# A change to a kernel

A Trainium2 kernel in Tile for eight cores. Each change is traced through the code before it is run; then its result is given, and at the end why.

## The inputs

From the reference program:

~~~python
D_MODEL = 1024
BATCH = 1
SEQ = 1024
DEPTH = 2
CHUNK = 64
N_MIXERS = 4
Q_BLOCK = 128
EPS = 1e-6
GMLP_CHUNK = 128
GMLP_WIDTH = 1024
GMLP_GROUPS = 8
GMLP_GROUP_DIM = GMLP_WIDTH // GMLP_GROUPS
DIFF_HEADS = 8
DIFF_HEAD_DIM = 64
DIFF_V_DIM = 2 * DIFF_HEAD_DIM
FOX_HEADS = 16
FOX_HEAD_DIM = 64
RNN_WIDTH = 1280
RNN_BLOCKS = 16
RNN_BLOCK_DIM = RNN_WIDTH // RNN_BLOCKS
RNN_CONV = 4
RGLRU_C = 8.0
D_FF = 2816
FFN_CONV = 3
REL_BUCKETS = 32
REL_MAX_DIST = 128
N_A = (DEPTH - 0 + N_MIXERS - 1) // N_MIXERS
N_B = (DEPTH - 1 + N_MIXERS - 1) // N_MIXERS
N_C = (DEPTH - 2 + N_MIXERS - 1) // N_MIXERS
N_D = (DEPTH - 3 + N_MIXERS - 1) // N_MIXERS
kernel_name = "hybrid_chunk_causal_interleaved_trunk"
~~~

The reference program's inputs, by name, type and shape, before any split over the cores:

~~~text
x: bfloat16 [1, 1024, 1024]
norm_g: bfloat16 [2, 4, 1024]
ffn_w_up: bfloat16 [2, 1024, 5632]
ffn_conv_w: bfloat16 [2, 3, 5632]
ffn_conv_b: bfloat16 [2, 5632]
ffn_w_down: bfloat16 [2, 2816, 1024]
rel_bias: bfloat16 [32, 8]
a_w_in: bfloat16 [1, 1024, 2048]
a_ln_g: bfloat16 [1, 1024]
a_ln_b: bfloat16 [1, 1024]
a_w_s: bfloat16 [1, 8, 128, 128]
a_b_s: bfloat16 [1, 8, 128]
a_w_out: bfloat16 [1, 1024, 1024]
b_w_in: bfloat16 [1, 1024, 3072]
b_lam: bfloat16 [1, 4, 64]
b_sub_g: bfloat16 [1, 128]
b_w_out: bfloat16 [1, 1024, 1024]
c_w_in: bfloat16 [0, 1024, 3088]
c_b_f: bfloat16 [0, 16]
c_w_out: bfloat16 [0, 1024, 1024]
d_w_in: bfloat16 [0, 1024, 2560]
d_conv_w: bfloat16 [0, 4, 1280]
d_conv_b: bfloat16 [0, 1280]
d_w_r: bfloat16 [0, 16, 80, 80]
d_b_r: bfloat16 [0, 1280]
d_w_i: bfloat16 [0, 16, 80, 80]
d_b_i: bfloat16 [0, 1280]
d_lam: bfloat16 [0, 1280]
d_w_out: bfloat16 [0, 1280, 1024]
~~~

## The kernel

This version passes the check below. Lines that stand in the diff are not repeated here, as marked.

~~~python
import math
import numpy as np
import concourse.bass as bass
import concourse.tile as tile
from concourse import mybir
F32 = mybir.dt.float32
BF16 = mybir.dt.bfloat16
ALU = mybir.AluOpType
ACT = mybir.ActivationFunctionType
AX = mybir.AxisListType
D = 1024
S = 1024
P = 128
NC = 8
KD = D // P
FF = 2816
FS = FF // NC
FT = [(0, 128), (128, 128), (256, 96)]
TR = 16
TJ = 96 // TR
EPS = 1e-6
LAMBDA_INIT = 0.8 - 0.6 * math.exp(-0.3)
MASKED = -1.0e30
NQ = 4
QK = KD // NQ
QC = D // NQ
GROUPS = [list(range(NC))]
SHARD = ("core_a", "core_b", "hbm")
def input_shard_spec():
    return {
        "x": (None, SHARD, None),
        "rel_bias": (None, SHARD),
    }
def _bucket(rel):
    n = abs(rel)
    edges = [8, 12, 16, 23, 32, 46, 64, 91]
    b = n if n < 8 else 7 + sum(n >= e for e in edges)
    return b + (16 if rel > 0 else 0)
def _bias_table():
    m = np.zeros((32, 384), np.float32)
    for j in range(383):
        m[_bucket(j - 255), j] += 1.0
    m[15, :] -= 1.0
    return m
def kernel(tc: tile.TileContext, ins: dict, outs: list) -> None:
    nc = tc.nc
    out = outs[0]
    pid = nc.sync.partition_id()
# ... lines 49 to 60 stand in the diff
            if after is not None:
# ... lines 62 to 75 stand in the diff
        for k0 in range(0, KD, 2):
            load(w_in[:, k0:k0 + 2, D:], a_in[:, k0:k0 + 2, D:])
        lnr = sb.tile([1, 3, D], BF16, name="lnr", tag="c4k")
        load(lnr[:, 0, :], ins["a_ln_g"][:, :])
        load(lnr[:, 1, :], ins["a_ln_b"][:, :])
        load(lnr[:, 2, :], ins["a_b_s"].rearrange("o g p -> o (g p)"))
        wsp = sb.tile([P, 8, P], BF16, name="wsp", tag="c2ka")
        load(wsp[:], ins["a_w_s"][0].rearrange("g (i j) q -> (g i) j q", j=8))
        for k0 in range(0, KD, 2):
            load(w_in[:, k0:k0 + 2, :D], a_in[:, k0:k0 + 2, :D])
        a_out = ins["a_w_out"][0].rearrange("(k p) c -> p k c", p=P)
        for k0 in range(0, KD, 2):
            load(w0[:, 16 + k0:18 + k0, :], a_out[:, k0:k0 + 2, :])
        def load_gain(i, l, r, after=None):
            g = wk.tile([P, D], BF16, name=f"gb{i}", tag="gb")
            load(g[:], ins["norm_g"][l, r].partition_broadcast(P), after)
            return g
        def load_up(layer, after=None):
            w = sb.tile([P, KD, 2, FS], BF16, name=f"wup{layer}", tag="wup")
            for gu in (1, 0):
                load(
                    w[:, :, gu, :],
                    ins["ffn_w_up"][layer].rearrange("(k p) c -> p k c", p=P)[:, :, bass.ds(pid * FS + gu * FF, FS)],
                    after,
                )
            return w
        def load_down(layer, after=None):
            w = sb.tile([P, 16 + TJ, D], BF16, name=f"wdn{layer}", tag="wd")
            rows = ins["ffn_w_down"][layer].rearrange("(r f) c -> r f c", r=NC)
            for t, (f0, fn) in enumerate(FT[:2]):
                for r0 in range(0, NC, 2):
                    load(w[:, t * 8 + r0:t * 8 + r0 + 2, :], rows[r0:r0 + 2, f0:f0 + fn, :].rearrange("r f c -> f r c"), after)
            for r in range(NC):
                load(w[r * TR:(r + 1) * TR, 16:, :], rows[r, 256:FS, :].rearrange("(j p) c -> p j c", p=TR), after)
            return w
        ident = sb.tile([P, P], BF16, name="ident")
# ... lines 112 to 263 stand in the diff
            mine = []
# ... lines 265 to 271 stand in the diff
                nc.vector.tensor_tensor(
                    out=m[:], in0=tp[:], in1=gT[:, q * QK:(q + 1) * QK, row:row + 1].to_broadcast([P, QK, P]), op=ALU.mult
                )
                mine.append(m)
            with tc.collective(replica_groups=GROUPS, shared_outs=[p_[:] for p_ in parts], sems=NQ) as cc:
                for q in range(NQ):
                    inc = cc.remote_dma_broadcast_einops(
                        parts[q][:], mine[q][:], remote_sem=cc.sems[q], repeat="R p k f -> S p R k f"
                    )
                    cc.wait_inc(cc.sems[q], inc, acquire=[parts[q][:]])
            return parts
        def ffn(layer, parts, wup, windows):
            mine = [sb.tile([P, NC, P], BF16, name=f"hid{layer}_{t}", tag=f"hid{t}") for t in range(3)]
            got = [sb.tile([P, NC, P], BF16, name=f"got{layer}_{t}", tag=f"got{t}") for t in range(3)]
            accs = {}
            def up(t, gu, q, h2):
                f0, fn = FT[t]
                acc = accs[t, gu]
                for k in range(QK):
                    last = nc.tensor.matmul(
                        acc[0:fn, half(h2)], lhsT=wup[:, q * QK + k, gu, f0:f0 + fn], rhs=parts[q][:, h2 * 4:(h2 + 1) * 4, k, :],
                        start=q == 0 and k == 0, stop=q == NQ - 1 and k == QK - 1,
                    )
                return last
            def conv(t, gu, out):
                f0, fn = FT[t]
                acc = accs[t, gu]
# ... lines 299 to 305 stand in the diff
                        bias=cvT[0:fn, t, bcol:bcol + 1],
                    )
                    for j in (1, 2):
                        d0 = max(c0, j)
                        nc.vector.scalar_tensor_tensor(
                            out=(out if j == 2 else c)[0:fn, d0:c1], in0=acc[0:fn, d0 - j:c1 - j],
                            scalar=cvT[0:fn, t, col + 2 - j:col + 3 - j], in1=c[0:fn, d0:c1], op0=ALU.mult, op1=ALU.add,
                        )
                    if c0 == 0 and out is not c:
                        nc.vector.tensor_copy(out[0:fn, 0:2], c[0:fn, 0:2])
# ... lines 316 to 322 stand in the diff
                            for h2 in range(2):
                                mark = up(t, gu, q, h2)
                else:
                    for gu in (1, 0):
                        for h2 in range(2):
                            for q in range(NQ):
                                mark = up(t, gu, q, h2)
                windows(t, mark)
                cu = wk.tile([P, 1024], BF16, name="cu", tag="b2k", bufs=6)
                conv(t, 1, cu)
                gl = wk.tile([P, 1024], BF16, name="gl", tag="b2k", bufs=6)
                cg = wk.tile([P, 1024], BF16, name="cg", tag="b2k", bufs=6)
                cuts = conv(t, 0, cg)
                hid = mine[t][0:fn].rearrange("p r f -> p (r f)")
                for c0, c1 in zip(cuts, cuts[1:]):
                    nc.scalar.activation(gl[0:fn, c0:c1], cg[0:fn, c0:c1], ACT.Gelu_apprx_tanh)
                    nc.vector.tensor_tensor(out=hid[:, c0:c1], in0=gl[0:fn, c0:c1], in1=cu[0:fn, c0:c1], op=ALU.mult)
                dst = got[t][:, 0:TJ, :] if t == 2 else got[t][:]
                with tc.collective(replica_groups=GROUPS, shared_outs=[dst], sems=1) as cc:
                    (recv,) = cc.sems
                    inc = cc.remote_dma_broadcast_einops(
                        dst, mine[t][0:fn], remote_sem=recv,
                        rearrange="R (j p) S f -> S (R p) j f" if t == 2 else "R p S f -> S p R f",
                        sizes={"p": TR} if t == 2 else None,
# ... lines 347 to 367 stand in the diff
            if t == 0:
                late["wdn0"] = load_down(0, mark)
                gb.append(load_gain(1, 0, 3, mark))
            elif t == 2:
                w1 = sb.tile([P, 24, D], BF16, name="w1", tag="w48")
                late["wo"] = w1[:, 0:8, :]
                late["wqkv"] = w1[:].rearrange("p a b -> p (a b)")[:, 8 * D:11 * D].rearrange("p (k j c) -> p k j c", k=KD, j=3)
                for j in range(3):
                    load(
                        late["wqkv"][:, :, j, :],
                        ins["b_w_in"][0].rearrange("(k p) c -> p k c", p=P)[:, :, bass.ds(pid * P + j * D, P)], mark,
# ... lines 379 to 429 stand in the diff
        nc.gpsimd.memset(qz[64:128, 0, :], 0.0)
# ... lines 431 to 443 stand in the diff
        gb.append(load_gain(2, 1, 1, mark))
# ... lines 445 to 558 stand in the diff
            nc.vector.scalar_tensor_tensor(out=h4[q][:], in0=t4[:, sl], scalar=r1[:], in1=h3[:, sl], op0=ALU.mult, op1=ALU.add)
        final = [sb.tile([P, NC, QC], BF16, name=f"final{q}", tag=f"every{q}") for q in range(NQ)]
        with tc.collective(replica_groups=GROUPS, shared_outs=[f[:] for f in final], sems=NQ) as cc:
            for q in range(NQ):
                inc = cc.remote_dma_broadcast_einops(
                    final[q][:], h4[q][:], remote_sem=cc.sems[q], repeat="R p f -> S p R f"
                )
                cc.wait_inc(cc.sems[q], inc, acquire=[final[q][:]])
        for q in range(NQ):
            nc.sync.dma_start(
                out=out[0, :, q * QC:(q + 1) * QC].rearrange("(r p) d -> p r d", p=P), in_=final[q][:]
            )
~~~

## The check

Each version is built for the chip and then run in the instruction-level simulator with its race detector on. The run must end, and the outputs must be finite and agree with the reference within bounds. A version can fail by a data race, a semaphore race, a deadlock, NaN or inf, wrong values, a read of memory that it has not written, or a refusal by the build. The simulator fills memory that was never written with NaN and refuses most reads of bytes that still belong to an earlier tile. Tile gives a tile its slot at its first write; tiles of one tag take their slots in the order in which the code first writes them, while other ready work may be reordered; a deadlock over slots is found when the kernel is built.

## Change 1, to the kernel above

~~~diff
--- before.py
+++ after.py
@@ -49,12 +49,16 @@
     with (
         tc.sbuf_pool(name="sb", bufs=1) as sb,
         tc.sbuf_pool(name="wk", bufs=2) as wk,
-        tc.psum_pool(name="ps", bufs=3) as ps,
-        tc.psum_pool(name="pt", bufs=2) as pt,
+        tc.psum_pool(name="ps", bufs=1) as ps,
         tc.tile_pool(name="dr", bufs=1, space=bass.MemoryType.DRAM) as dr,
     ):
-        def big(name):
-            return ps.tile([P, 1024], F32, name=name, tag="big")
+        def bank(i, shape, dt, name):
+            return ps.tile(shape, dt, name=name, offset=i * 2048)
+        def half(h):
+            return slice(h * 512, (h + 1) * 512)
+        def small(name, n=1):
+            return wk.tile([P, n], F32, name=name)
+        NOSYNC = mybir.DependencyInfo(mybir.DependencyClass.NoSync, mybir.DependencyReason.DATA)
         SYNC = mybir.DependencyInfo(mybir.DependencyClass.Sync, mybir.DependencyReason.DATA)
         def load(out, in_, after=None, eng=None):
             i = (eng or nc.sync).dma_start(out=out, in_=in_)
@@ -62,14 +66,14 @@
                 tc.add_manual_dep(i.ins, after.ins.name, SYNC, reason="load window")
             return i
         x_sb = sb.tile([P, D], BF16, name="x_sb")
-        load(x_sb[:], ins["x"][0])
+        load(x_sb[:], ins["x"][0], eng=nc.scalar)
         ident_d = nc.inline_tensor(np.eye(P, dtype=np.float32), name="ident_c")
         anti_d = nc.inline_tensor(np.ascontiguousarray(np.eye(P, dtype=np.float32)[::-1]), name="anti_c")
         btab_d = nc.inline_tensor(_bias_table(), name="btab_c")
         identf = wk.tile([P, P], F32, name="identf", tag="b2k", bufs=6)
-        load(identf[:], ident_d[:, :])
+        load(identf[:], ident_d[:, :], eng=nc.scalar)
         ng = sb.tile([8, D], BF16, name="ng")
-        load(ng[:], ins["norm_g"].rearrange("l r d -> (l r) d"))
+        load(ng[:], ins["norm_g"].rearrange("l r d -> (l r) d"), eng=nc.scalar)
         w0 = sb.tile([P, 24, D], BF16, name="w0", tag="w48")
         w_in = w0[:, 0:16, :].rearrange("p a b -> p (a b)").rearrange("p (k c) -> p k c", k=KD)
         a_in = ins["a_w_in"][0].rearrange("(k p) c -> p k c", p=P)
@@ -112,152 +116,191 @@
         nc.vector.tensor_copy(ident[:], identf[:])
         ones = sb.tile([1, P], BF16, name="ones")
         nc.vector.memset(ones[:], 1.0)
-        mhalf = sb.tile([P, 1], F32, name="mhalf")
+        mhalf = sb.tile([P, 4], F32, name="mhalf")
         nc.gpsimd.memset(mhalf[:], -0.5)
         onesf = sb.tile([1, P], F32, name="onesf")
         nc.vector.memset(onesf[:], 1.0)
-        def rstd_of(ms, name):
-            r = wk.tile([P, 1], F32, name=name)
+        def rstd_of(ms, name, n=1):
+            r = wk.tile([P, n], F32, name=name)
             nc.gpsimd.tensor_scalar(out=r[:], in0=ms, scalar1=EPS, scalar2=None, op0=ALU.add)
-            nc.gpsimd.tensor_tensor(out=r[:], in0=r[:], in1=mhalf[:], op=ALU.pow)
+            nc.gpsimd.tensor_tensor(out=r[:], in0=r[:], in1=mhalf[:, 0:n], op=ALU.pow)
             return r
-        def mean_square(src, name, width=D):
-            junk = wk.tile([P, 1024], BF16, name="junk", tag="b2k", bufs=6)
-            ms = wk.tile([P, 1], F32, name=name)
-            nc.scalar.activation(junk[:, 0:width], src, ACT.Square, scale=1.0 / math.sqrt(width), accum_out=ms[:])
-            return ms
-        gb = [load_gain(0, 0, 1)]
+        gb = []
+        gT = sb.tile([P, KD, 8], F32, name="gT")
+        junk = wk.tile([P, 1024], BF16, name="junk", tag="b2k", bufs=6)
+        ms = small("ms")
+        nc.scalar.activation(junk[:], x_sb[:], ACT.Square, scale=1.0 / 32.0, accum_out=ms[:])
+        hsq = small("hsq")
+        nc.gpsimd.tensor_scalar(out=hsq[:], in0=ms[:], scalar1=EPS, scalar2=None, op0=ALU.add)
+        rs = small("rs")
+        nc.gpsimd.tensor_tensor(out=rs[:], in0=hsq[:], in1=mhalf[:, 0:1], op=ALU.pow)
+        xn = wk.tile([P, D], BF16, name="xn", tag="b2k", bufs=6)
+        gp = bank(6, [P, KD, 8], BF16, "gp")
+        for k in range(KD):
+            nc.tensor.transpose(gp[:, k, :], ng[:, k * P:(k + 1) * P], ident[0:8, 0:8])
+        nc.vector.tensor_copy(gT[:], gp[:])
+        yT = []
+        for q in range(2):
+            nc.vector.tensor_scalar(out=xn[:, half(q)], in0=x_sb[:, half(q)], scalar1=rs[:], scalar2=None, op0=ALU.mult)
+            tp = bank(4 + q, [P, 4, P], BF16, f"xtp{q}")
+            for k in range(4):
+                nc.tensor.transpose(tp[:, k, :], xn[:, q * 512 + k * P:q * 512 + (k + 1) * P], ident[:])
+            dst = sb.tile([P, 4, P], BF16, name=f"yT{q}")
+            nc.vector.tensor_tensor(
+                out=dst[:], in0=tp[:], in1=gT[:, q * 4:q * 4 + 4, 0:1].to_broadcast([P, 4, P]), op=ALU.mult
+            )
+            yT += [dst[:, k, :] for k in range(4)]
+        z = [bank(h, [P, 512], F32, f"zv{h}") for h in range(2)]
+        for k in range(KD):
+            for h in range(2):
+                nc.tensor.matmul(
+                    z[h][:], lhsT=yT[k], rhs=w_in[:, k, D + h * 512:D + (h + 1) * 512], start=k == 0, stop=k == KD - 1
+                )
+        wst = sb.tile([P, 8, P], BF16, name="wst", tag="c2kb")
+        tp = bank(7, [P, 8, P], BF16, "wsp_t")
+        for j in range(8):
+            nc.tensor.transpose(tp[:, j, :], wsp[:, j, :], ident[:])
+        ln = wk.tile([P, 2, D], BF16, name="ln", tag="f4k", bufs=4)
+        for i in range(2):
+            for h in range(2):
+                lb = bank(4 + h, [P, 512], F32, f"lnb{i}{h}")
+                nc.tensor.matmul(lb[:], lhsT=ones[:], rhs=lnr[:, i, half(h)], start=True, stop=True)
+                nc.scalar.copy(ln[:, i, half(h)], lb[:])
+        v = wk.tile([P, D], F32, name="v", tag="f4k", bufs=4)
+        stats = wk.tile([P, 2, 6], F32, name="stats")
+        for h in range(2):
+            nc.scalar.activation(v[:, half(h)], z[h][:], ACT.Gelu_apprx_tanh)
+            nc.vector.bn_stats(stats[:, h, :], v[:, half(h)])
+        mv = wk.tile([P, 2], F32, name="mv")
+        nc.vector.bn_aggr(mv[:], stats[:])
+        rv = rstd_of(mv[:, 1:2], "rv")
+        vn = wk.tile([P, D], BF16, name="vn", tag="b2k", bufs=6)
+        nc.vector.tensor_scalar(out=vn[:], in0=v[:], scalar1=mv[:, 0:1], scalar2=rv[:], op0=ALU.subtract, op1=ALU.mult)
+        nc.vector.tensor_tensor(out=vn[:], in0=vn[:], in1=ln[:, 0, :], op=ALU.mult)
+        nc.vector.tensor_tensor(out=vn[:], in0=vn[:], in1=ln[:, 1, :], op=ALU.add)
+        nc.vector.tensor_copy(wst[:].rearrange("q g (i j) -> q j (g i)", j=8), tp[:])
+        nc.vector.memset(wst[64:128, :, 0:64], 0.0)
+        zu = [bank(2 + h, [P, 4, P], F32, f"zu{h}") for h in range(2)]
+        for k in range(KD):
+            for c in range(KD):
+                nc.tensor.matmul(
+                    zu[c // 4][:, c % 4, :], lhsT=w_in[:, k, c * P:(c + 1) * P], rhs=yT[k],
+                    start=k == 0 and c % 4 == 0, stop=k == KD - 1 and c % 4 == 3, skip_group_check=True,
+                )
+        sp = [bank(h, [P, 4, P], F32, f"sp{h}") for h in range(2)]
+        for g in range(8):
+            o = sp[g // 4][:, g % 4, :]
+            nc.tensor.matmul(o, lhsT=vn[:, g * P:(g + 1) * P], rhs=wst[:, g, :], start=True, stop=False)
+            nc.tensor.matmul(o, lhsT=ones[:], rhs=lnr[:, 2, g * P:(g + 1) * P], start=False, stop=True)
+        uT = wk.tile([P, 2, 512], BF16, name="uT", tag="b2k", bufs=6)
+        gated = wk.tile([P, KD, P], BF16, name="gated", tag="b2k", bufs=6)
+        for h in range(2):
+            nc.scalar.activation(uT[:, h, :], zu[h][:].rearrange("p c t -> p (c t)"), ACT.Gelu_apprx_tanh)
+            nc.vector.tensor_tensor(
+                out=gated[:, h * 4:h * 4 + 4, :].rearrange("p c t -> p (c t)"), in0=sp[h][:].rearrange("p c t -> p (c t)"),
+                in1=uT[:, h, :], op=ALU.mult,
+            )
+        y = [bank(4 + h, [P, 512], F32, f"y_a{h}") for h in range(2)]
+        for k in range(KD):
+            for h in range(2):
+                nc.tensor.matmul(y[h][:], lhsT=gated[:, k, :], rhs=w0[:, 16 + k, half(h)], start=k == 0, stop=k == KD - 1)
+        gb.append(load_gain(0, 0, 1))
         cv = sb.tile([16, FS], BF16, name="cv")
         for gu in range(2):
             src = bass.ds(pid * FS + gu * FF, FS)
             load(cv[6 * gu:6 * gu + 6, :], ins["ffn_conv_w"].rearrange("l j c -> (l j) c")[:, src])
             load(cv[12 + 2 * gu:14 + 2 * gu, :], ins["ffn_conv_b"][:, src])
         wup0 = load_up(0)
-        gT = sb.tile([P, KD, 8], F32, name="gT")
-        def transposed(src, row, name):
-            tp = pt.tile([P, KD, P], BF16, name="tp", tag="t")
-            for k in range(KD):
-                nc.tensor.transpose(tp[:, k, :], src[:, k * P:(k + 1) * P], ident[:])
-            dst = sb.tile([P, KD, P], BF16, name=name, tag="yT")
-            nc.vector.tensor_tensor(
-                out=dst[:], in0=tp[:], in1=gT[:, :, row:row + 1].to_broadcast([P, KD, P]), op=ALU.mult
-            )
-            return dst
-        ms = mean_square(x_sb[:], "ms")
-        rs = rstd_of(ms[:], "rs")
-        xn = wk.tile([P, D], BF16, name="xn", tag="b2k", bufs=6)
-        nc.vector.tensor_scalar(out=xn[:], in0=x_sb[:], scalar1=rs[:], scalar2=None, op0=ALU.mult)
-        gp = pt.tile([P, KD, 8], BF16, name="gp", tag="t")
-        for k in range(KD):
-            nc.tensor.transpose(gp[:, k, :], ng[:, k * P:(k + 1) * P], ident[0:8, 0:8])
-        nc.vector.tensor_copy(gT[:], gp[:])
-        yT = transposed(xn, 0, "yT")
-        wst = sb.tile([P, 8, P], BF16, name="wst", tag="c2kb")
-        tp = pt.tile([P, 8, P], BF16, name="wsp_t", tag="t")
-        for j in range(8):
-            nc.tensor.transpose(tp[:, j, :], wsp[:, j, :], ident[:])
-        nc.scalar.copy(
-            wst[:].rearrange("q g (i j) -> q j (g i)", j=8), tp[:]
-        )
-        nc.vector.memset(wst[64:128, :, 0:64], 0.0)
         cvT = sb.tile([P, 3, 16], F32, name="cvT")
-        tp = pt.tile([P, 3, 16], BF16, name="cv_t", tag="t")
+        tp = bank(7, [P, 3, 16], BF16, "cv_t")
         for t, (f0, fn) in enumerate(FT):
             nc.tensor.transpose(tp[0:fn, t, :], cv[:, f0:f0 + fn], ident[0:16, 0:16])
         for t, (f0, fn) in enumerate(FT):
             nc.vector.tensor_copy(cvT[0:fn, t, :], tp[0:fn, t, :])
-        zv = big("zv")
-        for h in range(2):
-            for k in range(KD):
-                nc.tensor.matmul(
-                    zv[:, h * 512:(h + 1) * 512], lhsT=yT[:, k, :], rhs=w_in[:, k, D + h * 512:D + (h + 1) * 512],
-                    start=k == 0, stop=k == KD - 1,
-                )
-        lnp = []
-        for h in range(2):
-            lb = big(f"lnb{h}")
-            for i in range(2):
-                nc.tensor.matmul(lb[:, i * 512:(i + 1) * 512], lhsT=ones[:], rhs=lnr[:, i, h * 512:(h + 1) * 512], start=True, stop=True)
-            lnp.append([lb[:, 0:512], lb[:, 512:1024]])
-        v = wk.tile([P, D], F32, name="v", tag="f4k", bufs=4)
-        stats = wk.tile([P, 2, 6], F32, name="stats")
-        for h in range(2):
-            nc.scalar.activation(v[:, h * 512:(h + 1) * 512], zv[:, h * 512:(h + 1) * 512], ACT.Gelu_apprx_tanh)
-            nc.vector.bn_stats(stats[:, h, :], v[:, h * 512:(h + 1) * 512])
-        mv = wk.tile([P, 2], F32, name="mv")
-        nc.vector.bn_aggr(mv[:], stats[:])
-        rv = rstd_of(mv[:, 1:2], "rv")
-        vn = wk.tile([P, D], BF16, name="vn", tag="b2k", bufs=6)
-        nc.vector.tensor_scalar(out=vn[:], in0=v[:], scalar1=mv[:, 0:1], scalar2=rv[:], op0=ALU.subtract, op1=ALU.mult)
-        for h in range(2):
-            sl = slice(h * 512, (h + 1) * 512)
-            nc.vector.tensor_tensor(out=vn[:, sl], in0=vn[:, sl], in1=lnp[h][0], op=ALU.mult)
-            nc.vector.tensor_tensor(out=vn[:, sl], in0=vn[:, sl], in1=lnp[h][1], op=ALU.add)
-        zu = big("zu")
-        uT = wk.tile([P, D], BF16, name="uT", tag="b2k", bufs=6)
-        for c in range(KD):
-            for k in range(KD):
-                nc.tensor.matmul(
-                    zu[:, c * P:(c + 1) * P], lhsT=w_in[:, k, c * P:(c + 1) * P], rhs=yT[:, k, :],
-                    start=k == 0, stop=k == KD - 1,
-                )
-        for h in range(2):
-            nc.scalar.activation(uT[:, h * 512:(h + 1) * 512], zu[:, h * 512:(h + 1) * 512], ACT.Gelu_apprx_tanh)
-        sp = big("sp")
-        for g in range(8):
-            nc.tensor.matmul(sp[:, g * P:(g + 1) * P], lhsT=vn[:, g * P:(g + 1) * P], rhs=wst[:, g, :], start=True, stop=False)
-            nc.tensor.matmul(sp[:, g * P:(g + 1) * P], lhsT=ones[:], rhs=lnr[:, 2, g * P:(g + 1) * P], start=False, stop=True)
-        gated = wk.tile([P, D], BF16, name="gated", tag="b2k", bufs=6)
-        for h in range(2):
-            sl = slice(h * 512, (h + 1) * 512)
-            nc.vector.tensor_tensor(out=gated[:, sl], in0=sp[:, sl], in1=uT[:, sl], op=ALU.mult)
-        y = big("y_a")
-        for h in range(2):
-            for k in range(KD):
-                nc.tensor.matmul(
-                    y[:, h * 512:(h + 1) * 512], lhsT=gated[:, k * P:(k + 1) * P], rhs=w0[:, 16 + k, h * 512:(h + 1) * 512],
-                    start=k == 0, stop=k == KD - 1,
-                )
-        def half(h):
-            return slice(h * 512, (h + 1) * 512)
-        def small(name, n=1):
-            return wk.tile([P, n], F32, name=name)
-        def residual(y, h_prev, g, name):
-            sq = small("sq", 6)
-            hh = small("hh")
+        rb = sb.tile([32, 1], BF16, name="rb")
+        load(rb[:], ins["rel_bias"][:, :])
+        btab = wk.tile([32, 384], F32, name="btab", tag="b2k", bufs=6)
+        load(btab[:], btab_d[:, :])
+        antif = wk.tile([P, P], F32, name="antif", tag="b2k", bufs=6)
+        load(antif[:], anti_d[:, :])
+        lam_row = sb.tile([1, 256], BF16, name="lam_row")
+        load(lam_row[:], ins["b_lam"].rearrange("o i d -> o (i d)"))
+        sg_row = sb.tile([1, P], BF16, name="sg_row")
+        load(sg_row[:], ins["b_sub_g"][:, :])
+        anti = sb.tile([P, P], BF16, name="anti")
+        nc.vector.tensor_copy(anti[:], antif[:])
+        lp = wk.tile([1, 2, 64], F32, name="lp")
+        lv = lam_row[:].rearrange("o (a b d) -> o a b d", a=2, b=2)
+        nc.vector.tensor_tensor(out=lp[:], in0=lv[:, :, 0, :], in1=lv[:, :, 1, :], op=ALU.mult)
+        ls = wk.tile([1, 2], F32, name="ls")
+        nc.vector.tensor_reduce(out=ls[:], in_=lp[:], axis=AX.X, op=ALU.add)
+        le = wk.tile([1, 2], F32, name="le")
+        nc.scalar.activation(le[:], ls[:], ACT.Exp)
+        nl = wk.tile([1, 1], F32, name="nl")
+        nc.vector.tensor_scalar(out=nl[:], in0=le[:, 1:2], scalar1=le[:, 0:1], scalar2=-LAMBDA_INIT, op0=ALU.subtract, op1=ALU.add)
+        nlp = bank(6, [P, 2], F32, "nlp")
+        nc.tensor.matmul(nlp[:, 0:1], lhsT=onesf[:], rhs=nl[:], start=True, stop=True)
+        neglam = sb.tile([P, 1], F32, name="neglam")
+        nc.vector.tensor_copy(neglam[:], nlp[:, 0:1])
+        sgp = bank(6, [P, 2], F32, "sgp")
+        nc.tensor.matmul(sgp[:, 0:1], lhsT=sg_row[:], rhs=ones[:, 0:1], start=True, stop=True)
+        subg = sb.tile([P, 1], F32, name="subg")
+        nc.vector.tensor_scalar(out=subg[:], in0=sgp[:, 0:1], scalar1=1.0 - LAMBDA_INIT, scalar2=None, op0=ALU.mult)
+        rbf = wk.tile([32, 1], F32, name="rbf")
+        nc.vector.tensor_copy(rbf[:], rb[:])
+        bp = bank(7, [1, 384], F32, "bp")
+        nc.tensor.matmul(bp[:], lhsT=rbf[:], rhs=btab[:], start=True, stop=True)
+        bhl = wk.tile([1, 2, 384], BF16, name="bhl", tag="b2k", bufs=6)
+        nc.vector.tensor_copy(bhl[:, 0, :], bp[:])
+        nc.vector.tensor_tensor(out=bhl[:, 1, :], in0=bp[:], in1=bhl[:, 0, :], op=ALU.subtract)
+        bdr = dr.tile([2, 384], BF16, name="bdr")
+        nc.sync.dma_start(out=bdr[:].rearrange("(o a) b -> o a b", o=1), in_=bhl[:])
+        hank = sb.tile([P, 2, 256], BF16, name="hank")
+        for a in range(2):
+            base = bdr[a:a + 1, 0:1]
+            nc.sync.dma_start(out=hank[:, a, :], in_=bass.AP(base.tensor, base.offset, [[1, P], [1, 256]]))
+        nc.vector.memset(hank[64:128, 0, 192:256], MASKED)
+        nc.vector.memset(hank[64:128, 1, 192:256], 0.0)
+        def rms_parts(y, g, name, extra=()):
+            sq = small("sq", 2)
+            t = wk.tile([P, D], F32, name="res_t", tag="f4k", bufs=4)
             junk = wk.tile([P, 1024], BF16, name="junk", tag="b2k", bufs=6)
-            nc.scalar.activation(junk[:], h_prev[:], ACT.Square, scale=1.0 / 32.0, accum_out=hh[:])
-            t = wk.tile([P, D], F32, name="res_t", tag="f4k", bufs=4)
-            junk2 = wk.tile([P, 1024], BF16, name="junk2", tag="b2k", bufs=6)
-            for h in range(2):
-                sl = half(h)
-                junk = wk.tile([P, 1024], BF16, name="junk", tag="b2k", bufs=6)
-                nc.scalar.activation(junk[:, 0:512], y[:, sl], ACT.Square, scale=1.0 / 32.0, accum_out=sq[:, h:h + 1])
-                nc.vector.tensor_tensor(out=t[:, sl], in0=y[:, sl], in1=g[:, sl], op=ALU.mult)
-                nc.scalar.activation(junk[:, 512:1024], t[:, sl], ACT.Square, scale=1.0 / 32.0, accum_out=sq[:, 2 + h:3 + h])
-                nc.vector.scalar_tensor_tensor(
-                    out=junk2[:, sl], in0=t[:, sl], scalar=2.0 / D, in1=h_prev[:, sl], op0=ALU.mult, op1=ALU.mult,
-                    accum_out=sq[:, 4 + h:5 + h],
-                )
+            for h in range(2):
+                nc.scalar.activation(junk[:, half(h)], y[h][:], ACT.Square, scale=1.0 / 32.0, accum_out=sq[:, h:h + 1])
+                nc.vector.tensor_tensor(out=t[:, half(h)], in0=y[h][:], in1=g[:, half(h)], op=ALU.mult)
             m1 = small("m1")
             nc.gpsimd.tensor_scalar(out=m1[:], in0=sq[:, 0:1], scalar1=sq[:, 1:2], scalar2=EPS, op0=ALU.add, op1=ALU.add)
             r1 = small("r1n")
-            nc.gpsimd.tensor_tensor(out=r1[:], in0=m1[:], in1=mhalf[:], op=ALU.pow)
+            nc.gpsimd.tensor_tensor(out=r1[:], in0=m1[:], in1=mhalf[:, 0:1], op=ALU.pow)
+            return t, r1
+        def residual(y, h_prev, hsq, g, name):
+            t, r1 = rms_parts(y, g, name)
+            bc = small("bc", 4)
+            junk = wk.tile([P, 1024], BF16, name="junkb", tag="b2k", bufs=6)
+            junk2 = wk.tile([P, 1024], BF16, name="junkc", tag="b2k", bufs=6)
+            for h in range(2):
+                nc.scalar.activation(junk[:, half(h)], t[:, half(h)], ACT.Square, scale=1.0 / 32.0, accum_out=bc[:, h:h + 1])
+                nc.vector.scalar_tensor_tensor(
+                    out=junk2[:, half(h)], in0=t[:, half(h)], scalar=2.0 / D, in1=h_prev[:, half(h)], op0=ALU.mult, op1=ALU.mult,
+                    accum_out=bc[:, 2 + h:3 + h],
+                )
             m2 = small("m2", 3)
-            nc.vector.tensor_scalar(out=m2[:, 0:1], in0=sq[:, 2:3], scalar1=sq[:, 3:4], scalar2=r1[:], op0=ALU.add, op1=ALU.mult)
-            nc.vector.tensor_scalar(out=m2[:, 1:2], in0=m2[:, 0:1], scalar1=sq[:, 4:5], scalar2=sq[:, 5:6], op0=ALU.add, op1=ALU.add)
-            nc.vector.tensor_scalar(out=m2[:, 2:3], in0=m2[:, 1:2], scalar1=r1[:], scalar2=hh[:], op0=ALU.mult, op1=ALU.add)
-            m3 = small("m3")
-            nc.gpsimd.tensor_scalar(out=m3[:], in0=m2[:, 2:3], scalar1=0.0, scalar2=EPS, op0=ALU.max, op1=ALU.add)
+            new_sq = small("hsq")
+            with tc.high_priority():
+                nc.vector.tensor_tensor(out=m2[:, 0:1], in0=bc[:, 2:3], in1=bc[:, 3:4], op=ALU.add)
+                nc.vector.tensor_scalar(out=m2[:, 1:2], in0=bc[:, 0:1], scalar1=bc[:, 1:2], scalar2=r1[:], op0=ALU.add, op1=ALU.mult)
+                nc.vector.tensor_scalar(out=m2[:, 2:3], in0=m2[:, 1:2], scalar1=m2[:, 0:1], scalar2=r1[:], op0=ALU.add, op1=ALU.mult)
+                sm = nc.vector.tensor_scalar(out=new_sq[:], in0=m2[:, 2:3], scalar1=hsq[:], scalar2=EPS, op0=ALU.add, op1=ALU.max)
             r2 = small("r2n")
-            nc.gpsimd.tensor_tensor(out=r2[:], in0=m3[:], in1=mhalf[:], op=ALU.pow)
+            nc.gpsimd.tensor_tensor(out=r2[:], in0=new_sq[:], in1=mhalf[:, 0:1], op=ALU.pow)
             hn = wk.tile([P, D], F32, name=name, tag="h")
             for q in range(NQ):
                 sl = slice(q * QC, (q + 1) * QC)
-                nc.vector.scalar_tensor_tensor(
+                i = nc.vector.scalar_tensor_tensor(
                     out=hn[:, sl], in0=t[:, sl], scalar=r1[:], in1=h_prev[:, sl], op0=ALU.mult, op1=ALU.add
                 )
-            return hn, r2
+                tc.add_manual_dep(i.ins, sm.ins.name, NOSYNC, reason="statistics first")
+            return hn, new_sq, r2
         def gather_tokens(h, r2, row, name):
             parts = [sb.tile([P, NC, QK, P], BF16, name=f"{name}_{q}", tag=f"every{q}") for q in range(NQ)]
             xn = wk.tile([P, D], BF16, name="xn", tag="b2k", bufs=6)
@@ -265,7 +308,7 @@
             for q in range(NQ):
                 sl = slice(q * QC, (q + 1) * QC)
                 nc.scalar.activation(xn[:, sl], h[:, sl], ACT.Copy, scale=r2[:])
-                tp = pt.tile([P, QK, P], BF16, name="tp", tag="t")
+                tp = bank(4 + q, [P, QK, P], BF16, f"{name}_tp{q}")
                 for k in range(QK):
                     nc.tensor.transpose(tp[:, k, :], xn[:, q * QC + k * P:q * QC + (k + 1) * P], ident[:])
                 m = sb.tile([P, QK, P], BF16, name=f"{name}_m{q}", tag=f"xT{q}")
@@ -299,7 +342,7 @@
                 c = wk.tile([P, 1024], F32, name=f"conv{gu}", tag="f4k", bufs=4)
                 col = gu * 6 + layer * 3
                 bcol = 12 + 2 * gu + layer
-                cuts = [0, 512, 1024] if t == 2 else [0, 1024]
+                cuts = [0, 1024]
                 for c0, c1 in zip(cuts, cuts[1:]):
                     nc.scalar.activation(
                         c[0:fn, c0:c1], acc[0:fn, c0:c1], ACT.Identity, scale=cvT[0:fn, t, col + 2:col + 3],
@@ -316,7 +359,7 @@
                 return cuts
             for t, (f0, fn) in enumerate(FT):
                 for gu in (1, 0):
-                    accs[t, gu] = big(f"up{layer}_{t}_{gu}")
+                    accs[t, gu] = bank((4 * t + 2 * (1 - gu)) % 6, [P, 1024], F32, f"up{layer}_{t}_{gu}")
                 if t == 0:
                     for q in range(NQ):
                         for gu in (1, 0):
@@ -347,21 +390,21 @@
                     )
                     cc.wait_inc(recv, inc, acquire=[dst])
             wdn = windows(3, mark)
-            y = big(f"yf{layer}")
+            y = [bank(h, [P, 512], F32, f"yf{layer}_{h}") for h in range(2)]
             for t in range(2):
                 for r in range(NC):
                     for h2 in range(2):
                         nc.tensor.matmul(
-                            y[:, half(h2)], lhsT=got[t][:, r, :], rhs=wdn[:, t * 8 + r, half(h2)],
+                            y[h2][:], lhsT=got[t][:, r, :], rhs=wdn[:, t * 8 + r, half(h2)],
                             start=t == 0 and r == 0, stop=False,
                         )
             for h2 in range(2):
                 for j in range(TJ):
                     last = nc.tensor.matmul(
-                        y[:, half(h2)], lhsT=got[2][:, j, :], rhs=wdn[:, 16 + j, half(h2)], start=False, stop=j == TJ - 1
+                        y[h2][:], lhsT=got[2][:, j, :], rhs=wdn[:, 16 + j, half(h2)], start=False, stop=j == TJ - 1
                     )
             return y, last
-        h1, r2 = residual(y, x_sb, gb[0], "h1")
+        h1, hsq, r2 = residual(y, x_sb, hsq, gb[0], "h1")
         parts = gather_tokens(h1, r2, 2, "ev0f")
         late = {}
         def windows0(t, mark):
@@ -379,51 +422,7 @@
                     )
             return late["wdn0"]
         y, _ = ffn(0, parts, wup0, windows0)
-        h2, r2 = residual(y, h1, gb[1], "h2")
-        rb = sb.tile([32, 1], BF16, name="rb")
-        load(rb[:], ins["rel_bias"][:, :], eng=nc.scalar)
-        btab = wk.tile([32, 384], F32, name="btab", tag="b2k", bufs=6)
-        load(btab[:], btab_d[:, :], eng=nc.scalar)
-        antif = wk.tile([P, P], F32, name="antif", tag="b2k", bufs=6)
-        load(antif[:], anti_d[:, :], eng=nc.scalar)
-        lam_row = sb.tile([1, 256], BF16, name="lam_row")
-        load(lam_row[:], ins["b_lam"].rearrange("o i d -> o (i d)"), eng=nc.scalar)
-        sg_row = sb.tile([1, P], BF16, name="sg_row")
-        load(sg_row[:], ins["b_sub_g"][:, :], eng=nc.scalar)
-        anti = sb.tile([P, P], BF16, name="anti")
-        nc.vector.tensor_copy(anti[:], antif[:])
-        lp = wk.tile([1, 2, 64], F32, name="lp")
-        lv = lam_row[:].rearrange("o (a b d) -> o a b d", a=2, b=2)
-        nc.vector.tensor_tensor(out=lp[:], in0=lv[:, :, 0, :], in1=lv[:, :, 1, :], op=ALU.mult)
-        ls = wk.tile([1, 2], F32, name="ls")
-        nc.vector.tensor_reduce(out=ls[:], in_=lp[:], axis=AX.X, op=ALU.add)
-        le = wk.tile([1, 2], F32, name="le")
-        nc.scalar.activation(le[:], ls[:], ACT.Exp)
-        nl = wk.tile([1, 1], F32, name="nl")
-        nc.vector.tensor_scalar(out=nl[:], in0=le[:, 1:2], scalar1=le[:, 0:1], scalar2=-LAMBDA_INIT, op0=ALU.subtract, op1=ALU.add)
-        nlp = pt.tile([P, 2], F32, name="nlp", tag="t")
-        nc.tensor.matmul(nlp[:, 0:1], lhsT=onesf[:], rhs=nl[:], start=True, stop=True)
-        neglam = sb.tile([P, 1], F32, name="neglam")
-        nc.vector.tensor_copy(neglam[:], nlp[:, 0:1])
-        sgp = pt.tile([P, 2], F32, name="sgp", tag="t")
-        nc.tensor.matmul(sgp[:, 0:1], lhsT=sg_row[:], rhs=ones[:, 0:1], start=True, stop=True)
-        subg = sb.tile([P, 1], F32, name="subg")
-        nc.vector.tensor_scalar(out=subg[:], in0=sgp[:, 0:1], scalar1=1.0 - LAMBDA_INIT, scalar2=None, op0=ALU.mult)
-        rbf = wk.tile([32, 1], F32, name="rbf")
-        nc.vector.tensor_copy(rbf[:], rb[:])
-        bp = pt.tile([1, 384], F32, name="bp", tag="t")
-        nc.tensor.matmul(bp[:], lhsT=rbf[:], rhs=btab[:], start=True, stop=True)
-        bhl = wk.tile([1, 2, 384], BF16, name="bhl", tag="b2k", bufs=6)
-        nc.vector.tensor_copy(bhl[:, 0, :], bp[:])
-        nc.vector.tensor_tensor(out=bhl[:, 1, :], in0=bp[:], in1=bhl[:, 0, :], op=ALU.subtract)
-        bdr = dr.tile([2, 384], BF16, name="bdr")
-        nc.sync.dma_start(out=bdr[:].rearrange("(o a) b -> o a b", o=1), in_=bhl[:])
-        hank = sb.tile([P, 2, 256], BF16, name="hank")
-        for a in range(2):
-            base = bdr[a:a + 1, 0:1]
-            nc.sync.dma_start(out=hank[:, a, :], in_=bass.AP(base.tensor, base.offset, [[1, P], [1, 256]]))
-        nc.vector.memset(hank[64:128, 0, 192:256], MASKED)
-        nc.vector.memset(hank[64:128, 1, 192:256], 0.0)
+        h2, hsq, r2 = residual(y, h1, hsq, gb[1], "h2")
         parts = gather_tokens(h2, r2, 4, "ev1a")
         wqkv, wo = late["wqkv"], late["wo"]
         qz = sb.tile([P, 2, S], BF16, name="qz", tag="c4k")
@@ -431,13 +430,13 @@
         nc.gpsimd.memset(qz[0:64, 1, :], 0.0)
         kT = sb.tile([P, S], BF16, name="kT", tag="c2ka")
         vv = sb.tile([P, NC, P], BF16, name="vv", tag="c2kb")
-        qks = [big(f"qk{h}") for h in range(2)]
+        qks = [[bank(2 * h + j, [P, 512], F32, f"qk{h}{j}") for j in range(2)] for h in range(2)]
         for q in range(NQ):
             for h in range(2):
                 for j in range(2):
                     for k in range(QK):
                         mark = nc.tensor.matmul(
-                            qks[h][:, half(j)], lhsT=wqkv[:, q * QK + k, j, :], rhs=parts[q][:, h * 4:h * 4 + 4, k, :],
+                            qks[h][j][:], lhsT=wqkv[:, q * QK + k, j, :], rhs=parts[q][:, h * 4:h * 4 + 4, k, :],
                             start=q == 0 and k == 0, stop=q == NQ - 1 and k == QK - 1,
                         )
         load(wo, ins["b_w_out"][0].rearrange("(k p) c -> p k c", p=P), mark)
@@ -445,114 +444,137 @@
         gb.append(load_gain(3, 1, 3, mark))
         wup1 = load_up(1, mark)
         wdn1 = load_down(1, mark)
-        for h in range(2):
-            nc.scalar.mul(qz[0:64, 0, half(h)], qks[h][0:64, 0:512], 0.125)
-            nc.scalar.mul(qz[64:128, 1, half(h)], qks[h][64:128, 0:512], 0.125)
-            nc.vector.tensor_copy(kT[:, half(h)], qks[h][:, 512:1024])
-        for h in range(2):
-            vp = pt.tile([P, 4, P], F32, name="vp", tag="t")
-            for r in range(4):
-                for k in range(KD):
-                    nc.tensor.matmul(
-                        vp[:, r, :], lhsT=parts[k // QK][:, h * 4 + r, k % QK, :], rhs=wqkv[:, k, 2, :],
-                        start=k == 0, stop=k == KD - 1,
-                    )
-            nc.vector.tensor_copy(vv[:, h * 4:h * 4 + 4, :], vp[:])
         oT = sb.tile([P, NC, P], BF16, name="oT", tag="hid0")
         oall = sb.tile([P, NC, P], BF16, name="oall", tag="got0")
-        def scores(t):
+        order = [7, 6, 5, 4, 3, 2, 1, 0]
+        ex, sums, recs, aTs, ops = {}, {}, {}, {}, {}
+        def score(s, i):
+            t = order[s]
             n = (t + 1) * P
             near0 = max(0, t - 1) * P
             cuts = sorted({0, near0, n} | {c for c in (512,) if c < n})
-            ex = []
-            sm = wk.tile([P, 2], F32, name="sm")
-            for i in range(2):
-                sc = big(f"sc{t}_{i}")
-                for c0, c1 in zip(cuts, cuts[1:]):
-                    near = c0 >= near0
-                    nc.tensor.matmul(
-                        sc[:, c0:c1], lhsT=qz[:, i, t * P:(t + 1) * P], rhs=kT[:, c0:c1], start=True, stop=not near
-                    )
-                    if near:
-                        hk = c0 - (t - 1) * P
-                        for a in range(2):
-                            nc.tensor.matmul(
-                                sc[:, c0:c1], lhsT=anti[:], rhs=hank[:, a, hk:hk + c1 - c0], start=False, stop=a == 1
-                            )
-                nm = wk.tile([P, 1], F32, name=f"nm{i}")
-                nc.vector.tensor_reduce(out=nm[:], in_=sc[:, 0:n], axis=AX.X, op=ALU.max, negate=True)
-                e = wk.tile([P, S], BF16, name=f"e{i}", tag="b2k", bufs=6)
-                nc.scalar.activation(e[:, 0:n], sc[:, 0:n], ACT.Exp, bias=nm[:], accum_out=sm[:, i:i + 1])
-                ex.append(e)
-            return ex, sm
-        def mix(t, ex, sm):
-            r = wk.tile([P, 2], F32, name="rsum")
-            nc.vector.reciprocal(r[:], sm[:])
+            sc = bank(2 * i, [P, 1024 if n > 512 else 512], F32, f"sc{t}_{i}")
+            for c0, c1 in zip(cuts, cuts[1:]):
+                near = c0 >= near0
+                nc.tensor.matmul(sc[:, c0:c1], lhsT=qz[:, i, t * P:(t + 1) * P], rhs=kT[:, c0:c1], start=True, stop=not near)
+                if near:
+                    hk = c0 - (t - 1) * P
+                    for a in range(2):
+                        nc.tensor.matmul(sc[:, c0:c1], lhsT=anti[:], rhs=hank[:, a, hk:hk + c1 - c0], start=False, stop=a == 1)
+            if i == 0:
+                sums[s] = wk.tile([P, 2], F32, name="sm")
+            nm = wk.tile([P, 1], F32, name=f"nm{i}")
+            nc.vector.tensor_reduce(out=nm[:], in_=sc[:, 0:n], axis=AX.X, op=ALU.max, negate=True)
+            e = wk.tile([P, S], BF16, name=f"e{i}", tag="b2k", bufs=6)
+            ex[s, i] = e
+            return lambda: nc.scalar.activation(e[:, 0:n], sc[:, 0:n], ACT.Exp, bias=nm[:], accum_out=sums[s][:, i:i + 1])
+        def weigh(s):
+            r = wk.tile([P, 2], F32, name="rsum", bufs=5)
+            nc.vector.reciprocal(r[:], sums[s][:])
             cf = wk.tile([P, 1], F32, name="cf")
-            nc.vector.tensor_scalar(out=cf[:], in0=sm[:, 0:1], scalar1=r[:, 1:2], scalar2=neglam[:], op0=ALU.mult, op1=ALU.mult)
+            nc.gpsimd.tensor_scalar(out=cf[:], in0=sums[s][:, 0:1], scalar1=r[:, 1:2], scalar2=neglam[:], op0=ALU.mult, op1=ALU.mult)
             dg = wk.tile([P, P], BF16, name="dg")
-            nc.vector.tensor_scalar(out=dg[:], in0=ident[:], scalar1=cf[:], scalar2=None, op0=ALU.mult)
-            aT = wk.tile([P, S], BF16, name="aT", tag="b2k", bufs=6)
-            for b0 in range(0, t + 1, 4):
+            nc.gpsimd.tensor_scalar(out=dg[:], in0=ident[:], scalar1=cf[:], scalar2=None, op0=ALU.mult)
+            recs[s] = r
+            return dg
+        def mix(s, dg):
+            t = order[s]
+            aTs[s] = wk.tile([P, S], BF16, name="aT", tag="b2k", bufs=6)
+            todo = []
+            for n_, b0 in enumerate(range(0, t + 1, 4)):
                 bn = min(4, t + 1 - b0)
-                ap_ = pt.tile([P, 512], F32, name="ap", tag="t")
+                m = bank(4 + n_, [P, 512], F32, f"ap{t}_{b0}")
                 for b in range(b0, b0 + bn):
                     for i in range(2):
                         nc.tensor.matmul(
-                            ap_[:, (b - b0) * P:(b - b0 + 1) * P], lhsT=ex[i][:, b * P:(b + 1) * P],
+                            m[:, (b - b0) * P:(b - b0 + 1) * P], lhsT=ex[s, i][:, b * P:(b + 1) * P],
                             rhs=ident[:] if i == 0 else dg[:], start=i == 0, stop=i == 1,
                         )
-                if b0 == 0:
-                    nc.scalar.copy(aT[:, b0 * P:(b0 + bn) * P], ap_[:, 0:bn * P])
-                else:
-                    nc.vector.tensor_copy(aT[:, b0 * P:(b0 + bn) * P], ap_[:, 0:bn * P])
-            return aT, r
-        def apply(t, aT, r):
-            op = pt.tile([P, P], F32, name="op", tag="t")
+                todo.append((aTs[s][:, b0 * P:(b0 + bn) * P], m[:, 0:bn * P]))
+            return todo
+        osq = [wk.tile([P, 4], F32, name=f"osq{g}", bufs=1) for g in range(2)]
+        def apply(s):
+            t = order[s]
+            g, w = divmod(s, 4)
+            if w == 0:
+                ops[g] = bank(6, [P, 4, P], F32, f"o{g}")
             for b in range(t + 1):
-                nc.tensor.matmul(op[:], lhsT=aT[:, b * P:(b + 1) * P], rhs=vv[:, b, :], start=b == 0, stop=b == t)
-            o = wk.tile([P, P], F32, name="o")
-            nc.vector.tensor_scalar(out=o[:], in0=op[:], scalar1=r[:, 0:1], scalar2=None, op0=ALU.mult)
-            ms = mean_square(o[:], "ms", width=P)
-            rs = rstd_of(ms[:], "rs")
-            on = wk.tile([P, P], BF16, name="on")
-            nc.vector.tensor_scalar(out=on[:], in0=o[:], scalar1=rs[:], scalar2=None, op0=ALU.mult)
-            tp = pt.tile([P, P], BF16, name="otp", tag="t")
-            nc.tensor.transpose(tp[:], on[:], ident[:])
-            nc.vector.tensor_scalar(out=oT[:, t, :], in0=tp[:], scalar1=subg[:], scalar2=None, op0=ALU.mult)
-        order = [1, 2, 3, 7, 6, 5, 4, 0]
-        scored, mixed = {}, {}
-        for s in range(NC + 2):
-            if s < NC:
-                scored[s] = scores(order[s])
-            if 1 <= s <= NC:
-                mixed[s - 1] = mix(order[s - 1], *scored.pop(s - 1))
-            if s >= 2:
-                apply(order[s - 2], *mixed.pop(s - 2))
+                nc.tensor.matmul(ops[g][:, w, :], lhsT=aTs[s][:, b * P:(b + 1) * P], rhs=vv[:, b, :], start=b == 0, stop=b == t)
+        def square(s):
+            g, w = divmod(s, 4)
+            junk = wk.tile([P, P], BF16, name="ojunk")
+            nc.scalar.activation(junk[:], ops[g][:, w, :], ACT.Square, scale=recs[s][:, 0:1], accum_out=osq[g][:, w:w + 1])
+        def finish(g):
+            rr = small("rr", 4)
+            nc.gpsimd.tensor_scalar(out=rr[:], in0=osq[g][:], scalar1=1.0 / P, scalar2=EPS, op0=ALU.mult, op1=ALU.add)
+            nc.gpsimd.tensor_tensor(out=rr[:], in0=rr[:], in1=mhalf[:], op=ALU.pow)
+            for w in range(4):
+                nc.gpsimd.tensor_tensor(out=rr[:, w:w + 1], in0=rr[:, w:w + 1], in1=recs[4 * g + w][:, 0:1], op=ALU.mult)
+            on = wk.tile([P, 4, P], BF16, name="on")
+            nc.vector.tensor_tensor(out=on[:], in0=ops[g][:], in1=rr[:].unsqueeze(2).to_broadcast([P, 4, P]), op=ALU.mult)
+            tp = bank(7, [P, 4, P], BF16, f"otp{g}")
+            for w in range(4):
+                nc.tensor.transpose(tp[:, w, :], on[:, w, :], ident[:])
+            t0 = order[4 * g + 3]
+            for w in range(4):
+                assert order[4 * g + w] == t0 + 3 - w
+            nc.vector.tensor_scalar(
+                out=oT[:, t0:t0 + 4, :], in0=tp[:, ::-1, :], scalar1=subg[:], scalar2=None, op0=ALU.mult
+            )
+        with tc.manual_schedule(engines={mybir.EngineType.PE, mybir.EngineType.Activation, mybir.EngineType.DVE}):
+            for h in range(2):
+                nc.vector.tensor_copy(kT[:, half(h)], qks[h][1][:])
+            for h in (1, 0):
+                nc.scalar.mul(qz[0:64, 0, half(h)], qks[h][0][0:64, :], 0.125)
+                nc.scalar.mul(qz[64:128, 1, half(h)], qks[h][0][64:128, :], 0.125)
+            dgs, evacs = {}, {}
+            for s in range(NC + 2):
+                e0 = score(s, 0) if s < NC else None
+                if 1 <= s <= NC:
+                    dgs[s - 1] = weigh(s - 1)
+                if e0:
+                    e0()
+                if s >= 2:
+                    apply(s - 2)
+                e1 = score(s, 1) if s < NC else None
+                if s < 2:
+                    h = s
+                    vp = bank(4 + h, [P, 4, P], F32, f"vp{h}")
+                    for r in range(4):
+                        for k in range(KD):
+                            nc.tensor.matmul(
+                                vp[:, r, :], lhsT=parts[k // QK][:, h * 4 + r, k % QK, :], rhs=wqkv[:, k, 2, :],
+                                start=k == 0, stop=k == KD - 1,
+                            )
+                if 1 <= s <= NC:
+                    if s == 1:
+                        nc.vector.tensor_copy(vv[:, 0:4, :], vps[0][:])
+                        nc.vector.tensor_copy(vv[:, 4:8, :], vp[:])
+                    todo = mix(s - 1, dgs[s - 1])
+                    nc.scalar.copy(*todo[0])
+                if s == 0:
+                    vps = [vp]
+                if e1:
+                    e1()
+                if 1 <= s <= NC and len(todo) > 1:
+                    nc.vector.tensor_copy(*todo[1])
+                if s >= 2:
+                    square(s - 2)
+                if s == 5:
+                    finish(0)
+            finish(1)
         with tc.collective(replica_groups=GROUPS, shared_outs=[oall[:]], sems=1) as cc:
             (recv,) = cc.sems
             inc = cc.remote_dma_broadcast_einops(oall[:], oT[:], remote_sem=recv, rearrange="R p S f -> S p R f")
             cc.wait_inc(recv, inc, acquire=[oall[:]])
-        y = big("y_b")
+        y = [bank(h, [P, 512], F32, f"y_b{h}") for h in range(2)]
         for h in range(2):
             for k in range(KD):
-                nc.tensor.matmul(
-                    y[:, h * 512:(h + 1) * 512], lhsT=oall[:, k, :], rhs=wo[:, k, h * 512:(h + 1) * 512],
-                    start=k == 0, stop=k == KD - 1,
-                )
-        h3, r2 = residual(y, h2, gb[2], "h3")
+                nc.tensor.matmul(y[h][:], lhsT=oall[:, k, :], rhs=wo[:, k, half(h)], start=k == 0, stop=k == KD - 1)
+        h3, hsq, r2 = residual(y, h2, hsq, gb[2], "h3")
         parts = gather_tokens(h3, r2, 6, "ev1f")
         y, _ = ffn(1, parts, wup1, lambda t, mark: wdn1)
-        sq = small("sq", 6)
-        t4 = wk.tile([P, D], F32, name="res_t", tag="f4k", bufs=4)
-        for h in range(2):
-            junk = wk.tile([P, 1024], BF16, name="junk", tag="b2k", bufs=6)
-            nc.scalar.activation(junk[:, 0:512], y[:, half(h)], ACT.Square, scale=1.0 / 32.0, accum_out=sq[:, h:h + 1])
-            nc.vector.tensor_tensor(out=t4[:, half(h)], in0=y[:, half(h)], in1=gb[3][:, half(h)], op=ALU.mult)
-        m1 = small("m1")
-        nc.gpsimd.tensor_scalar(out=m1[:], in0=sq[:, 0:1], scalar1=sq[:, 1:2], scalar2=EPS, op0=ALU.add, op1=ALU.add)
-        r1 = small("r1n")
-        nc.gpsimd.tensor_tensor(out=r1[:], in0=m1[:], in1=mhalf[:], op=ALU.pow)
+        t4, r1 = rms_parts(y, gb[3], "h4")
         h4 = [wk.tile([P, QC], BF16, name=f"h4_{q}") for q in range(NQ)]
         for q in range(NQ):
             sl = slice(q * QC, (q + 1) * QC)
~~~

### Trace

1. Inventory, in diff order.
   - The pools `ps` (bufs 3, tag "big") and `pt` become one `ps` with fixed offsets, `bank(i, ...)` at `i * 2048`. `half`, `small` and `NOSYNC` move up.
   - x, identf and ng load on `nc.scalar`.
   - `mhalf` becomes [P, 4].
   - The layer-0 mixer is rewritten over banks 0-7; `yT` becomes two tiles, and the layer norm rows go to an SBUF tile `ln`.
   - The bias and lambda setup moves before the first residual (banks 6, 7, tag b2k).
   - `residual` carries `hsq`.
   - `gather_tokens` uses banks 4-7, ffn banks 0-5.
   - Attention is reordered under `manual_schedule`, with tags b2k, rsum, sm, dg and osq.
   - The tail uses `rms_parts`.

2. Names. Is anything read before it is written? `half`, `small` and `hsq` are defined before use. `yT += [dst[:, k, :] for k in range(4)]` gives eight entries, read as `yT[k]`. `gT` is filled from `gp` before the `dst` multiply. `vps` is set at s=0 and read at s=1. `todo` is set for 1 ≤ s ≤ 8, and its later reader carries the same guard. `neglam`, `subg`, `anti` and `hank` are written before the attention code. No dangling reference to `big`, `pt` or `transposed` remains in the printed lines.

3. Mixer banks. xtp0/1 hold 4, 5; gp 6; zv 0, 1; wsp_t 7; lnb{i}{h} 4, 5 twice; zu 2, 3; sp 0, 1; y_a 4, 5. Each reuse follows the last reader in code order: zv's Gelu before sp (sp needs `vn`, which needs `v`), and the `ln` copies before y_a. No tile crosses 2 KiB: [P, 512] F32 is exactly one bank, [P, 8, P] BF16 also 2 KiB.

4. Does zu's interleaved accumulation lose sums? `start=k == 0 and c % 4 == 0` sets the flag on the first matmul of each bank only. At k=0, c=0 clears the bits of bank 2; c=1..3 find clear bits and overwrite; c=4 does the same for bank 3. At k=1 all columns add, through k=7. The Trainium skill's PSUM page names exactly this idiom for disjoint columns on the same quadrants. At k=0 all eight read the same loaded `w_in` slice and `yT[0]`, so none becomes ready ahead of the starter. In sp each g finishes its pair before the next start; cleared bits leave data in place. Sums hold.

5. Arithmetic of `residual`. With h = h_prev + r1·t, the mean square is hsq + r1·(2/D)Σt·h_prev + r1²·Σt²/D. The code gives `bc[0]+bc[1]` times r1, plus `m2[0]` (the 2/D term), times r1, plus `hsq`. EPS enters once in the initial `hsq` and is carried, with `ALU.max` as floor; r2 is the power -0.5. Tag hsq has two slots: the third writer needs the first, whose last reader was residual one. `hn` waits for `sm` by a NOSYNC edge on one engine, a backward edge only. Correct.

6. FFN banks, `(4 * t + 2 * (1 - gu)) % 6`: t=0 gives 0-1 (gu 1), 2-3 (gu 0); t=1 gives 4-5, 0-1; t=2 gives 2-3, 4-5. Then yf takes 0, 1, after t=1's gate conv. The gather's tp on 4..7 is read into `m` before t=1 uses 4-5. In layer 1, y_b in 0, 1 is consumed by `rms_parts` before up writes there. `cuts = [0, 1024]` still covers every column.

7. Moved setup: nlp, then sgp in bank 6; cv_t, then bp in bank 7. b2k first writes run identf, junk, xn, vn, uT, gated, then btab, antif, bhl. btab, antif and bhl each need a free slot: identf is released after the `ident` copy; junk is written by one activation; xn is read by the eight transposes. None of these waits on something later. The `wup0` load stands before them on sync, so a sync stall there does not hold the weights. Could the raw `bass.AP` read of `bdr` outrun its write? Its tensor is `base.tensor` of the same DRAM tile, so the dependency is visible.

8. Attention slots, b2k with six: first writes are e0(0), e1(0), e0(1), aT(0), e1(1), e0(2), aT(1), e1(2), e0(3). The seventh, aT(1) at s=2, needs e0(0) or e1(0), released by mix(0) at s=1. The eighth takes the other. e0(3) can take aT(0), released by apply(0) at s=2. aT(2) and e1(3) at s=3 can take e0(1) and e1(1), released by mix(1) at s=2. The steady live set is two exponentials per adjacent step and two aT, at most six, and every release is earlier in program order.

9. Queue order under `manual_schedule`. PE: score(0,0), score(0,1), vp0, score(1,0), score(1,1), vp1, mix(0). score(1,1) needs banks 2-3 from e1(0), issued at s=0. mix(0) with t=7 writes banks 4, 5, held by vp0/vp1; the DVE copies to `vv` are issued before it and wait on vp1, earlier on PE. ACT: e0(1), copy of mix(0), e1(1); the copy waits on PE, whose mix waits on `dg` from weigh(0), whose sums came at s=0. No cycle. At s=8, e0 and e1 are None, weigh(7) runs; at s=9 apply(7), square(7), then finish(1).

10. Does o1 overwrite o0? apply(3) and square(3) occur at s=5, then `finish(0)` reads `ops[0]`; apply(4) at s=6 first writes o1 in bank 6. rsum has five: weigh(4) at s=5 fills the fifth, and weigh(5) at s=6 needs recs[0], whose last readers are in finish(0) at s=5. sm and dg with two are each read a step later.

11. Reversal and scale. Group 0 covers t=7,6,5,4, t0=4, w holds t0+3-w; `tp[:, ::-1, :]` puts w=3 at t0. Right, and the assert agrees. cf = sum0·r1·neglam, so aT is e0 + cf·e1 and needs r0: the square uses `scale=recs[s][:, 0:1]`, and rr is multiplied by r0. Group means over P follow. Values agree. A negative step reads PSUM in bf16, legal for a VectorE read.

12. Legality. GpSimd ops touch only SBUF, among it `ms`, `sums`, `recs`, `ident`, `osq`, `rr`. Each new VectorE op has at most one PSUM tensor: `ops[g]` with `rr`, `sp` with `uT`, `bp` with `bhl`. Score slices keep inside banks: t=4 cuts 0, 384, 512, 640, with hk 0 then 128; t=0 has hk 128.

13. Weighing. No fault found. The riskiest access is bank 6's change from o0 to o1, closed by `if s == 5: finish(0)` ahead of apply(4); next is the b2k ring, closed by mix(s-1) preceding e0(s+1). What stays open is how the builder treats fixed-offset tiles and the SBUF sum, neither of which points to failure. A pass is the forecast.

Verdict before the run: it passes the check (chance of passing: 83 in 100).

### Result

The version passed the check.

## Why change 1 passed

A near version deadlocked:

~~~text
concourse.bass_interp.DeadlockException: Deadlock detected!
Tile o1_1209 (needed by I-1210, InstMatmult from kernel.py::502) is waiting for a slot of tag 'offset=12288 bytes=2048 bufs=1 align_bytes=32' of pool 'ps' (bufs=1); all of that tag's slots are held by o0_1007.
If the tiles on a line above must be live at the same time, raise bufs= for their tag or give some of them another tag.
If tiles on the same bytes must be live at the same time, give one of them other bytes, for example with offset= or a larger ring window.
Core 0, ins I-1211, InstMatmult from kernel.py::502 deadlocked waiting for instruction I-1210, InstMatmult from kernel.py::502 to start in instruction I-1211
[cut]
~~~

From that version to this one:

~~~diff
--- before.py
+++ after.py
@@ -561,5 +561,5 @@
                 if s >= 2:
                     square(s - 2)
-                if s == 6:
+                if s == 5:
                     finish(0)
             finish(1)
~~~

The place that broke in the near version is bank 6. `ops[g] = bank(6, [P, 4, P], F32, f"o{g}")` puts both output groups on the same bytes with one slot, so o1's first matmul, in `apply(4)` at s=6, needs every reader of o0 finished.

Those readers are `square(0)` to `square(3)`, the last at s=5, and the multiply in `finish(0)` that reads `ops[g][:]`. The line `if s == 5:` issues that multiply after `square(3)` and before anything of trip 6.

The near version had `if s == 6:`. Its message says o1 waits for the offset=12288 slot (6 × 2048, bank 6) held by o0. There `finish(0)` stands behind `apply(4)`. `manual_schedule` names PE, ACT and DVE. The likely cycle, since the printed part of the message names, besides the two tiles, only the PE pair, is this: PE stops at `apply(4)`, so the later `score(6, 1)` matmul never runs. The DVE reduction for that score therefore never completes, and the DVE multiply that would release o0 is queued behind it.

The message gives the one slot of that tag and its holder, o0. The rule behind it is Tile's: a slot is released only when every access to its tile is done.

On a chip. No chip run of this version is shown, and a pass in the simulator leaves that open.

The trace in hindsight. The forecast was right, and Step 10 decided it: `finish(0)` at s=5 precedes `apply(4)` at s=6.

One clause there is false: "sm and dg with two are each read a step later". It holds for `sm`, but `dg` is made by `dgs[s - 1] = weigh(s - 1)` and read by `mix(s - 1, dgs[s - 1])` in the same trip. Its slots are safe all the same. Step 1 also says that `NOSYNC` moves up, but the diff only adds it: no earlier definition is removed. Nothing in the forecast rests on that.

Step 10 named the waiting resource but not the DVE and PE queue order that makes a late `finish(0)` a cycle.

The result settles step 13's open doubts for this build: fixed-offset tiles are accepted with these orders, and the SBUF sum fits.

To carry over. When groups of results share one fixed PSUM bank under a manual schedule, list every reader of the old group and check that each can run before the new group's first write, on engines whose earlier queued work does not wait for that write.
